# Separate landing buffers and earlier start for the weight units whose low half is formed by an accumulating DMA

A Trainium2 kernel in raw Bass, reviewed for correctness before it was run.

## The reference

~~~python
import math
import jax, jax.numpy as jnp
from jax import lax
import numpy as np
D_MODEL = 1024
BATCH = 1
SEQ = 256
DEPTH = 2
N_MIXERS = 2
HEAD_DIM = 64
N_Q_HEADS = D_MODEL // HEAD_DIM
N_KV_HEADS = N_Q_HEADS // 4
GQA_GROUP = N_Q_HEADS // N_KV_HEADS
WINDOW = 128
BLOCK = 128
REL_BUCKETS = 32
REL_MAX_DIST = 128
QKV_DIM = (N_Q_HEADS + 2 * N_KV_HEADS) * HEAD_DIM
CHUNK = 128
D_FFN_SG = 6 * D_MODEL
D_GATE = D_FFN_SG // 2
N_SG_GROUPS = 8
SG_GROUP_DIM = D_GATE // N_SG_GROUPS
N_KEYS = 128
N_EXPERTS = N_KEYS * N_KEYS
PEER_HEADS = 8
PEER_TOPK = 16
D_KEY = 256
D_HALF = D_KEY // 2
TOKEN_CHUNK = 128
NORM_EPS = 1e-6
LN_EPS = 1e-5
N_ATTN_LAYERS = (DEPTH + N_MIXERS - 1) // N_MIXERS
N_SG_LAYERS = DEPTH // N_MIXERS
kernel_name = "hybrid_swa_gmlp_peer_encoder"
def rms_norm(x, g):
    xf = x.astype(jnp.float32)
    y = xf * lax.rsqrt(jnp.mean(xf * xf, axis=-1, keepdims=True) + NORM_EPS)
    return (y * g.astype(jnp.float32)).astype(x.dtype)
def t5_bucket(rel):
    nb = REL_BUCKETS // 2
    max_exact = nb // 2
    ret = jnp.where(rel > 0, nb, 0)
    n = jnp.abs(rel)
    nf = jnp.maximum(n, 1).astype(jnp.float32)
    large = max_exact + (jnp.log(nf / max_exact) / math.log(REL_MAX_DIST / max_exact)
                         * (nb - max_exact)).astype(jnp.int32)
    large = jnp.minimum(large, nb - 1)
    return ret + jnp.where(n < max_exact, n, large)
def windowed_gqa_attention(h, w_in, w_out, sink, rel_table):
    B, S, _ = h.shape
    nb = S // BLOCK
    qkv = h @ w_in
    q, k, v = jnp.split(qkv, [N_Q_HEADS * HEAD_DIM, (N_Q_HEADS + N_KV_HEADS) * HEAD_DIM], axis=-1)
    q = q.reshape(B, nb, BLOCK, N_KV_HEADS, GQA_GROUP, HEAD_DIM) * (HEAD_DIM ** -0.5)
    k = k.reshape(B, S, N_KV_HEADS, HEAD_DIM)
    v = v.reshape(B, S, N_KV_HEADS, HEAD_DIM)
    pad = ((0, 0), (BLOCK, BLOCK), (0, 0), (0, 0))
    kp = jnp.pad(k, pad).reshape(B, nb + 2, BLOCK, N_KV_HEADS, HEAD_DIM)
    vp = jnp.pad(v, pad).reshape(B, nb + 2, BLOCK, N_KV_HEADS, HEAD_DIM)
    def band(t):
        return jnp.concatenate([t[:, :-2], t[:, 1:-1], t[:, 2:]], axis=2)
    kb, vb = band(kp), band(vp)
    qi = jnp.arange(BLOCK)[:, None]
    kj = jnp.arange(3 * BLOCK)[None, :]
    rel = kj - BLOCK - qi
    bias = rel_table[t5_bucket(rel)]
    bias = bias.astype(jnp.float32).transpose(2, 0, 1).reshape(N_KV_HEADS, GQA_GROUP, BLOCK, 3 * BLOCK)
    key_pos = (jnp.arange(nb)[:, None] - 1) * BLOCK + jnp.arange(3 * BLOCK)[None, :]
    valid = (jnp.abs(rel) <= WINDOW)[None] & ((key_pos >= 0) & (key_pos < S))[:, None, :]
    sink_f = sink.astype(jnp.float32).reshape(N_KV_HEADS, GQA_GROUP, 1, 1)
    def attend(args):
        qb, kb_, vb_, m = args
        s = jnp.einsum('bqhgd,bkhd->bhgqk', qb, kb_).astype(jnp.float32) + bias
        s = jnp.where(m, s, -jnp.inf)
        mx = jnp.maximum(jnp.max(s, axis=-1, keepdims=True), sink_f)
        p = jnp.exp(s - mx)
        denom = jnp.sum(p, axis=-1, keepdims=True) + jnp.exp(sink_f - mx)
        p = (p / denom).astype(vb_.dtype)
        return jnp.einsum('bhgqk,bkhd->bqhgd', p, vb_)
    out = lax.map(attend, (q.transpose(1, 0, 2, 3, 4, 5), kb.transpose(1, 0, 2, 3, 4),
                           vb.transpose(1, 0, 2, 3, 4), valid))
    out = out.transpose(1, 0, 2, 3, 4, 5).reshape(B, S, N_Q_HEADS * HEAD_DIM)
    return out @ w_out
def chunked_spatial_gating(h, w_in, ln_g, ln_b, w_sp, b_sp, w_out):
    B, S, _ = h.shape
    nc = S // CHUNK
    z = jax.nn.gelu(h @ w_in)
    u, v = jnp.split(z, 2, axis=-1)
    vf = v.astype(jnp.float32)
    mu = jnp.mean(vf, axis=-1, keepdims=True)
    var = jnp.mean(jnp.square(vf - mu), axis=-1, keepdims=True)
    v = ((vf - mu) * lax.rsqrt(var + LN_EPS) * ln_g.astype(jnp.float32)
         + ln_b.astype(jnp.float32)).astype(h.dtype)
    v = v.reshape(B, nc, CHUNK, N_SG_GROUPS, SG_GROUP_DIM)
    mixed = jnp.einsum('gpq,bcqgd->bcpgd', w_sp, v) + b_sp.T[None, None, :, :, None]
    gated = u * mixed.reshape(B, S, D_GATE)
    return gated @ w_out
def peer(h, w_query, sub_keys, expert_down, expert_up):
    B, S, D = h.shape
    T = B * S
    x = h.reshape(T, D)
    q = (x @ w_query).reshape(T, PEER_HEADS, 2, D_HALF)
    s = jnp.einsum('thcd,hckd->thck', q, sub_keys).astype(jnp.float32)
    s1, i1 = lax.top_k(s[:, :, 0], PEER_TOPK)
    s2, i2 = lax.top_k(s[:, :, 1], PEER_TOPK)
    cand = (s1[..., :, None] + s2[..., None, :]).reshape(T, PEER_HEADS, PEER_TOPK * PEER_TOPK)
    cidx = (i1[..., :, None] * N_KEYS + i2[..., None, :]).reshape(T, PEER_HEADS, PEER_TOPK * PEER_TOPK)
    top_s, pos = lax.top_k(cand, PEER_TOPK)
    idx = jnp.take_along_axis(cidx, pos, axis=-1)
    gate = jax.nn.softmax(top_s, axis=-1).astype(h.dtype)
    nch = T // TOKEN_CHUNK
    def experts(args):
        xc, ic, gc = args
        a = jax.nn.gelu(jnp.einsum('cd,chkd->chk', xc, expert_down[ic]))
        return jnp.einsum('chk,chkd->cd', a * gc, expert_up[ic])
    y = lax.map(experts, (x.reshape(nch, TOKEN_CHUNK, D),
                          idx.reshape(nch, TOKEN_CHUNK, PEER_HEADS, PEER_TOPK),
                          gate.reshape(nch, TOKEN_CHUNK, PEER_HEADS, PEER_TOPK)))
    return y.reshape(B, S, D)
def setup_inputs(seed: int = 0) -> dict:
    key = jax.random.key(seed)
    ks = jax.random.split(key, 20)
    nrm = jax.random.normal
    f32 = jnp.float32
    return {
        "x": nrm(ks[0], (BATCH, SEQ, D_MODEL), f32),
        "rel_table": 0.5 * nrm(ks[1], (REL_BUCKETS, N_Q_HEADS), f32),
        "mix_norm_g": 1.0 + 0.05 * nrm(ks[2], (DEPTH, D_MODEL), f32),
        "attn_w_in": nrm(ks[3], (N_ATTN_LAYERS, D_MODEL, QKV_DIM), f32) * D_MODEL ** -0.5,
        "attn_w_out": nrm(ks[4], (N_ATTN_LAYERS, N_Q_HEADS * HEAD_DIM, D_MODEL), f32) * (N_Q_HEADS * HEAD_DIM) ** -0.5,
        "attn_sink": 0.5 * nrm(ks[5], (N_ATTN_LAYERS, N_Q_HEADS), f32),
        "sg_w_in": nrm(ks[6], (N_SG_LAYERS, D_MODEL, D_FFN_SG), f32) * D_MODEL ** -0.5,
        "sg_ln_g": 1.0 + 0.05 * nrm(ks[7], (N_SG_LAYERS, D_GATE), f32),
        "sg_ln_b": 0.02 * nrm(ks[8], (N_SG_LAYERS, D_GATE), f32),
        "sg_w_spatial": nrm(ks[9], (N_SG_LAYERS, N_SG_GROUPS, CHUNK, CHUNK), f32) * CHUNK ** -0.5,
        "sg_b_spatial": 1.0 + 0.02 * nrm(ks[10], (N_SG_LAYERS, N_SG_GROUPS, CHUNK), f32),
        "sg_w_out": nrm(ks[11], (N_SG_LAYERS, D_GATE, D_MODEL), f32) * D_GATE ** -0.5,
        "ffn_norm_g": 1.0 + 0.05 * nrm(ks[12], (DEPTH, D_MODEL), f32),
        "peer_w_query": nrm(ks[13], (DEPTH, D_MODEL, PEER_HEADS * D_KEY), f32) * D_MODEL ** -0.5,
        "peer_sub_keys": nrm(ks[14], (DEPTH, PEER_HEADS, 2, N_KEYS, D_HALF), f32) * D_HALF ** -0.5,
        "peer_down": nrm(ks[15], (DEPTH, N_EXPERTS, D_MODEL), f32) * D_MODEL ** -0.5,
        "peer_up": nrm(ks[16], (DEPTH, N_EXPERTS, D_MODEL), f32) * PEER_HEADS ** -0.5,
        "final_norm_g": 1.0 + 0.05 * nrm(ks[17], (D_MODEL,), f32),
    }
def reference(x, rel_table, mix_norm_g, attn_w_in, attn_w_out, attn_sink, sg_w_in, sg_ln_g,
              sg_ln_b, sg_w_spatial, sg_b_spatial, sg_w_out, ffn_norm_g, peer_w_query,
              peer_sub_keys, peer_down, peer_up, final_norm_g):
    h = x
    for i in range(DEPTH):
        j = i // N_MIXERS
        hn = rms_norm(h, mix_norm_g[i])
        if i % N_MIXERS == 0:
            h = h + windowed_gqa_attention(hn, attn_w_in[j], attn_w_out[j], attn_sink[j], rel_table)
        else:
            h = h + chunked_spatial_gating(hn, sg_w_in[j], sg_ln_g[j], sg_ln_b[j],
                                           sg_w_spatial[j], sg_b_spatial[j], sg_w_out[j])
        h = h + peer(rms_norm(h, ffn_norm_g[i]), peer_w_query[i], peer_sub_keys[i],
                     peer_down[i], peer_up[i])
    return rms_norm(h, final_norm_g)
_drawn_inputs = setup_inputs
def setup_inputs(seed=0):
    import zlib
    import numpy as np
    out = dict(_drawn_inputs(seed))
    spreads = {}
    factors = {}
    for name, (base, spread) in spreads.items():
        noise = np.random.default_rng([zlib.crc32(name.encode()), seed]).standard_normal(out[name].shape)
        drawn = base * np.exp(spread * noise) if base else spread * noise
        out[name] = __import__('jax').numpy.asarray(drawn.astype(out[name].dtype))
    for name, factor in factors.items():
        out[name] = (out[name] * factor).astype(out[name].dtype)
    return out
~~~

## The kernel before

This version passed the check below.

Parts that the change does not touch are left out, as marked.

~~~python
from contextlib import ExitStack
import numpy as np
import concourse.bass as bass
from concourse import mybir
F32 = mybir.dt.float32
F32R = mybir.dt.float32r
BF16 = mybir.dt.bfloat16
U16 = mybir.dt.uint16
U32 = mybir.dt.uint32
ALU = mybir.AluOpType
ACT = mybir.ActivationFunctionType
AX = mybir.AxisListType
P = 128
D = 1024
T = 256
TT = T // P
KD = D // P
DEPTH = 2
HEADS, DH = 16, 64
PAIRS = HEADS // 2
KEYS = 3 * P
BUCKETS, MAX_DIST = 32, 128
FF = 3072
FT = FF // P
PH, TOPK, NK = 8, 16, 128
ITEMS = TT * PH
P1_BANKS = 4
WIDE, NARROW = 4, 4
CAND = WIDE * TOPK + (TOPK - WIDE) * NARROW
HALF = NK // 2
SLOT = 7
SLOTS_FROM = 2
FIRST_ITEMS = 3
ZERO_UNITS = 4
TURN_ORDER = (0, 2, 1, 3, 4, 6, 5, 7)
FILL = 16
START_FILL = 30
PACE_FROM = tuple(range(11, 139, 8))
G_TILES = 4
RMS_EPS, LN_EPS = 1e-6, 1e-5
MASKED = -1.0e30
LOWEST = -3.0e38
GROUP = 4
RAW = 4
SPLIT = 4
AHEAD = 2
ATTN_UNITS, SG_V_UNITS, SG_UNITS, QUERY_UNITS = 20, 24, 72, 16
MIX_UNITS = (ATTN_UNITS, SG_UNITS)
SG_LOADS = 16
MIX_P1 = (10, FT)
FIRST_HEADS = 4
MIX_OPERANDS = PAIRS + 2
# ... lines 53 to 56 left out
ROWS_OF_THREE = ((0, 6), (6, 11), (11, 16))
# ... lines 58 to 61 left out
PAIRED = ((0, 32, 4),)
# ... lines 63 to 66 left out
MOVED_GROUPS, MOVED_COLUMN = range(7, 21), 3
def moved(n):
    return n // GROUP in MOVED_GROUPS and n % GROUP == MOVED_COLUMN
def moved_until(n):
    return sum(moved(m) for m in range(n))
def paired_until(n):
# ... lines 73 to 91 left out
def build(nc, x, attn_units, sg_units, query_units, down_units, up_units, sub_keys, rel_table, bucket_map, sink,
          mix_g, final_g, ln_g, ln_b, w_spatial, b_spatial, out):
    h_kept = nc.dram_tensor("h_kept", (P, TT * D), F32, kind="Internal").ap()
    gates = [nc.dram_tensor(f"gates{n}", (NK, P, T), F32, kind="Internal").ap() for n in range(DEPTH)]
    bias_rows = nc.dram_tensor("bias_rows", (HEADS, 4 * P), F32, kind="Internal").ap()
    with ExitStack() as ctx:
        def sb(name, shape, dt=F32):
            return ctx.enter_context(nc.sbuf_tensor(name, shape, dt))
        def sem(name):
            return ctx.enter_context(nc.semaphore(name))
# ... lines 102 to 121 left out
        acts = big[:, :].rearrange("p (i t) -> p i t", t=T)
        def part(at, n):
            return big[:, at:at + n]
        HI = HALF * T
        H_COLUMN = HALF + 48
        KEYS_COLUMN = HALF + 22
        SCORES_COLUMN = NK - 22
# ... lines 129 to 167 left out
        by16 = part(o + 304, 8).bitcast(U16)
        by4 = part(o + 312, 8).bitcast(U16)
        pos2 = part(o + 320, 32).bitcast(U16).rearrange("p (s n e) -> p s n e", s=2, e=2)
        hit = part(o + 352, 256).bitcast(BF16).rearrange("p (s n k) -> p s n k", s=2, k=TOPK)
        chosen = part(o + 608, TOPK)
        doubled = part(o + 624, TOPK)
        vals = part(o + 640, 32).rearrange("p (m k) -> p m k", m=2)
        ids2 = part(o + 672, 16).bitcast(U16).rearrange("p (k e) -> p k e", e=2)
        ids = part(o + 688, 128).bitcast(U16).rearrange("p (t h k) -> p t h k", t=TT, h=PH)
        def earlier(head):
            n = TOPK * TOPK * head
            product = part(SCORES_COLUMN * T, n).rearrange("p (n k) -> p n k", n=TOPK)
            same = part(SCORES_COLUMN * T + n, n // 2).bitcast(BF16).rearrange("p (n k) -> p n k", n=TOPK)
            return product, same
        gain_row = part(HI + 10240, D)
        psum = ctx.enter_context(nc.psum_tensor("psum", [P, 8, 512], F32))
        y = [psum[:, 2 * t:2 * t + 2, :] for t in range(TT)]
        p1 = [psum[:, 4 + s, 0:T] for s in range(P1_BANKS)]
        pv = psum[:, 4, T:2 * T]
        pv_last = [psum[:, 4, T:T + P], psum[:, 6, 0:P]]
        pg = [psum[:, 6 + s, :] for s in range(2)]
        def turn_at(z, k):
            bank = ((4, 5, 6, 7) if z == 2 else (6, 7, 0, 1))[k // 2]
            return psum[:, bank, T * (k % 2):T * (k % 2) + T]
        landed = [sem(f"landed{s}") for s in range(RAW)]
        hi_done = sem("hi_done")
        lo_done = sem("lo_done")
        low_begun = sem("low_begun")
        low_moved = sem("low_moved")
        used = sem("used")
        p1_read = sem("p1_read")
# ... lines 199 to 256 left out
        out_done = sem("out_done")
        out_stored = sem("out_stored")
        unit0, p10 = [], []
        at, pt = 0, 0
        for layer in range(DEPTH):
            e = dict(mix=at, query=at + MIX_UNITS[layer])
            e["down"] = e["query"] + QUERY_UNITS
            e["up"] = e["down"] + NK
            at = e["up"] + NK
            unit0.append(e)
            p = dict(mix=pt, query=pt + MIX_P1[layer])
            p["down"] = p["query"] + QUERY_UNITS
            pt = p["down"] + NK
            p10.append(p)
        l0 = [dict(mix=0, up=MIX_OPERANDS), dict(mix=MIX_OPERANDS + NK, up=MIX_OPERANDS + NK + FT)]
        def lows(n):
            return n + 1 - sum(moved(g - e["down"]) for e in unit0 for g in range(e["down"], e["up"]) if g <= n)
        def moves(layer, n):
            return 16 * (layer * moved_until(NK) + moved_until(n + 1))
        block = ctx.enter_context(nc.Block())
        @block.sync
        def _(sp):
            def load(n, source, i=0):
                if not (isinstance(i, int) and n < RAW):
                    sp.wait_ge(lo_done, i * GROUP + lows(n - RAW))
                sp.dma_start(raw[n % RAW][:, :], source).then_inc(landed[n % RAW], 16)
            def stream(first, count, source, start=0):
                passes = count // GROUP
                if first == 0:
                    for c in range(GROUP):
                        load(c, source(0, c))
                    start = 1
                with sp.Fori(start, passes) as i:
                    for c in range(GROUP):
# ... lines 291 to 293 left out
            for t in range(TT):
                sp.dma_start(h[:, t, :], x[t * P:(t + 1) * P, :]).then_inc(x_landed[t], 16)
            sp.dma_start(table[0:BUCKETS, :], rel_table).then_inc(table_landed, 16)
            sp.dma_start(bucket_sb[0:BUCKETS + 1, :], bucket_map).then_inc(table_landed, 16)
            for layer in range(DEPTH):
                u = unit0[layer]
                stream(u["mix"], MIX_UNITS[layer], rows((attn_units, sg_units)[layer]))
                queries = rows(query_units[layer])
                for c in range(GROUP):
                    if c == 2:
                        sp.wait_ge(h_done, 4 * (2 * layer + 1))
                        sp.dma_start(h_kept, h.rearrange("p t d -> p (t d)")).then_inc(h_stored, 16)
                    load(u["query"] + c, queries(0, c))
                stream(u["query"], QUERY_UNITS, queries, 1)
                downs = rows(down_units[layer])
                def load_behind_moved(c, i):
                    n = u["down"] + c
                    slot = raw[n % RAW]
                    if c == MOVED_COLUMN:
                        sp.wait_ge(hi_done, i * GROUP + (n - RAW + 1))
                        sp.wait_ge(low_moved, i * 16 + 16 * (layer * moved_until(NK) - MOVED_GROUPS.start))
                    else:
                        at = u["down"] + GROUP * MOVED_GROUPS.start + c
                        sp.wait_ge(lo_done, i * (GROUP - 1) + (lows(at) - (GROUP - 1) * (MOVED_GROUPS.start + 1)))
                    sp.dma_start(slot[:, :], downs(i, c)).then_inc(landed[n % RAW], 16)
                with sp.Fori(0, MOVED_GROUPS.start + 1) as i:
                    for c in range(GROUP):
                        load(u["down"] + c, downs(i, c), i)
                with sp.Fori(MOVED_GROUPS.start + 1, MOVED_GROUPS.stop + 1) as i:
                    for c in range(GROUP):
                        load_behind_moved(c, i)
                with sp.Fori(MOVED_GROUPS.stop + 1, NK // GROUP) as i:
                    for c in range(GROUP):
                        n = u["down"] + c
                        sp.wait_ge(lo_done, i * GROUP + (lows(n + GROUP * MOVED_GROUPS.stop) - GROUP * (MOVED_GROUPS.stop + 1)))
                        sp.dma_start(raw[n % RAW][:, :], downs(i, c)).then_inc(landed[n % RAW], 16)
                def up_weights(c, i):
                    load(u["up"] + c, up_units[layer][:, bass.ds((i * GROUP + c) * D, D)], i)
                def up_gates(c, i):
                    sp.wait_ge(gated_up, i * GROUP + (layer * NK + c - G_TILES + 1))
                    sp.dma_start(g_t[c][:, :], gates[layer][bass.ds(i * GROUP + c, 1), :, :].rearrange("o p t -> (o p) t")
                                 ).then_inc(g_landed[c], 16)
                for c in range(GROUP):
                    up_weights(c, 0)
                sp.wait_ge(added[layer][0], 16 * PH * TOPK)
                for c in range(GROUP):
                    sp.dma_start(g_t[c][:, 0:P], gates[layer][c, :, 0:P]).then_inc(g_landed[c], 16)
                sp.wait_ge(added[layer][1], 16 * PH * TOPK)
                for c in range(GROUP):
                    sp.dma_start(g_t[c][:, P:T], gates[layer][c, :, P:T]).then_inc(g_second[c], 16)
                with sp.Fori(1, NK // GROUP) as i:
                    for c in range(GROUP):
                        up_weights(c, i)
                        up_gates(c, i)
            for q in range(2 * TT):
                t, cols = q // 2, slice(D // 2 * (q % 2), D // 2 * (q % 2) + D // 2)
                sp.wait_ge(out_done, q + 1)
                sp.dma_start(out[t * P:(t + 1) * P, cols], scaled[:, t, cols]).then_inc(out_stored, 16)
            sp.wait_ge(out_stored, 16 * 2 * TT)
        @block.gpsimd
        def _(pool):
# ... lines 355 to 379 left out
            def load_keys(layer):
                pool.dma_start(keys_t.rearrange("p n k -> p (n k)"), sub_keys[layer]).then_inc(keys_landed, 16)
            def clear(layer, chunks, at):
                for q in chunks:
                    pool.wait_ge(used, at(q))
                    pool.dma_start(gates[layer][ZERO_UNITS * q:ZERO_UNITS * q + ZERO_UNITS].rearrange("i p t -> p i t"),
                                   zeros[:, :].rearrange("p (o t) -> p o t", o=1).broadcast_to([P, ZERO_UNITS, T])
                                   ).then_inc(zeroed, 16)
            def scatter(layer):
                pool.wait_ge(zeroed, 16 * (layer + 1) * (NK // ZERO_UNITS))
                flat = bass.AP(gates[layer].tensor, 0, [[1, NK * P * T], [1, 1]])
                for m in range(ITEMS):
                    t, head = m % TT, m // TT
                    pool.wait_ge(gate_done, ITEMS * layer + m + 1)
                    pool.wait_ge(named, ITEMS * layer + m + 1)
                    if head:
                        pool.wait_ge(added[layer][t], 16 * TOPK * head)
                    for k in range(TOPK):
                        if k % 2 == 0:
                            at = PACE_FROM[m] + k // 2
                            pool.wait_ge(used, unit0[layer]["query"] + at)
                            n = at - QUERY_UNITS + 2
                            if moved(n):
                                pool.wait_ge(low_begun, moves(layer, n) // 16)
                                pool.dma_start(w_lo[(unit0[layer]["down"] + n) % SPLIT][:, :].bitcast(F32),
                                               raw[(unit0[layer]["down"] + n) % RAW][:, :], accum_op=ALU.add
                                               ).then_inc(low_moved, 16)
                        pool.indirect_dma_start(flat, bass.IndirectOffsetOnAxis(address[:, TOPK * m + k:TOPK * m + k + 1], 0),
                                                whole[:, t, head, k:k + 1], None, element_offset=P * t
                                                ).then_inc(added[layer][t], 16)
            roots()
            pool.wait_ge(bias_row_done, 1)
            pool.dma_start(bias_rows, bias_row_sb[0:HEADS, :]).then_inc(bias_stored, 16)
            pool.wait_ge(bias_stored, 16)
            for first, stop, landed_bias in ((0, FIRST_HEADS, bias_landed), (FIRST_HEADS, HEADS, bias_rest)):
                pool.dma_start(bias[:, first:stop, :],
                               bass.AP(bias_rows.tensor, first * 4 * P, [[1, P], [4 * P, stop - first], [1, KEYS]])
                               ).then_inc(landed_bias, 16)
            pool.wait_ge(used, 8)
            load_keys(0)
            pool.wait_ge(made, 7)
            for layer in range(DEPTH):
# ... lines 422 to 434 left out
                if layer == 0:
                    at = up + HALF
                    for q in range(4):
                        c = slice(q * FF // 4, (q + 1) * FF // 4)
                        for where, what in ((g_bc[:, c], ln_g[c].partition_broadcast(P)),
                                            (b_bc[:, c], ln_b[c].partition_broadcast(P)),
                                            (wsp.rearrange("p j q -> p (j q)")[:, c],
                                             w_spatial.rearrange("p j q -> p (j q)")[:, c])):
                            pool.wait_ge(used, at)
                            pool.dma_start(where, what).then_inc(sg_landed, 16)
                            at += 3
                    for q in range(4):
                        c = slice(q * FF // 4, (q + 1) * FF // 4)
                        pool.wait_ge(used, at)
                        pool.dma_start(bsp.rearrange("p j q -> p (j q)")[:, c], b_spatial[c].partition_broadcast(P)
                                       ).then_inc(sg_landed, 16)
                        at += 3
                    pool.wait_ge(used, up + KEYS_COLUMN + 16 * NK // T)
                    load_keys(1)
                for t in range(TT):
                    pool.wait_ge(used, up + H_COLUMN + (t + 1) * (D // T))
                    pool.dma_start(h[:, t, :], h_kept[:, t * D:(t + 1) * D]).then_inc(h_landed, 16)
                if layer:
                    pool.dma_start(gain_row, final_g.partition_broadcast(P)).then_inc(gain_landed, 16)
            roots()
        @block.scalar
        def _(act):
            def split_hi(n, i=0, group=GROUP):
                turns = group // RAW
                act.wait_ge(landed[n % RAW], i * (16 * turns) + 16 * (n // RAW + 1))
                if not (isinstance(i, int) and n < SPLIT):
                    act.wait_ge(used, i * group + (n - SPLIT + 1))
                act.copy(w_hi[n % SPLIT][:, :], raw[n % RAW][:, :]).then_inc(hi_done, 1)
            def squares_first(z):
                if z == 0:
                    act.wait_ge(x_landed[0], 16)
                else:
                    act.wait_ge(h_done, 4 * (z - 1) + 2)
                act.activation(scaled[:, 0, :], h[:, 0, :], ACT.Square, scale=D ** -0.5, accum_out=stat[:, 2, 0:1]
                               ).then_inc(sq_done, 1)
            def squares_second(z):
                if z == 0:
                    act.wait_ge(x_landed[1], 16)
                else:
                    act.wait_ge(h_done, 4 * (z - 1) + 3)
                act.activation(scaled[:, 1, 0:D // 2], h[:, 1, 0:D // 2], ACT.Square, scale=D ** -0.5,
                               accum_out=stat[:, 2, 1:2]).then_inc(sq_done, 1)
            def norm_parts(z):
                for at, k in enumerate(TURN_ORDER):
                    act.wait_ge(turned, 4 * z + k // 2 + 1)
                    if at > 1:
                        act.wait_ge(xl_done, KD * z + at - 1)
                    act.activation(x_hi[:, k, :], turn_at(z, k), ACT.Copy, scale=gains[:, z, k:k + 1]).then_inc(xh_done, 1)
            act.preload_act_table(ACT.Exp)
            squares_first(0)
            squares_second(0)
            split_hi(0)
            act.wait_ge(bias_row_pe, 1)
            act.copy(bias_row_sb[0:HEADS, :], psum[0:HEADS, 4, :]).then_inc(bias_row_done, 1)
            act.wait_ge(const_landed, 32)
            for layer in range(DEPTH):
                u, p = unit0[layer], p10[layer]
                norm_parts(2 * layer)
                if layer == 0:
                    split_hi(1)
                    for j in range(2):
                        split_hi(j + AHEAD)
                        act.wait_ge(used, j + 1)
                        act.copy(k_t[:, j, :], p1[0]).then_inc(p1_read, 1)
                    split_hi(2 + AHEAD)
                    split_hi(3 + AHEAD)
                    act.wait_ge(used, 4)
                    for t in range(TT):
                        act.copy(v_at[:, t, :], pg[t][:, 0:256]).then_inc(v_read, 1)
                    def take_queries(j, unit, i=0):
                        act.wait_ge(used, i * GROUP + (unit + 1))
                        if j or not isinstance(i, int):
                            act.wait_ge(sc_done, i * 2 + j)
                        act.copy(q_back, p1[0].rearrange("p (b q) -> p b q", b=2)).then_inc(p1_read, 1)
                    def exponentials_of(j, b, i=0):
                        act.wait_ge(nm_done, i * 4 + (2 * j + b + 1))
# ... lines 516 to 531 left out
                    def pair(j, i=0):
# ... lines 533 to 545 left out
                        if uw:
                            act.wait_ge(used, i * GROUP + (uw + 1))
                        act.copy(l_hi[0][:, :], pv).then_inc(l_hi_done, 1)
                    def take_last(j, b):
                        act.wait_ge(pt_done, 2 * j + b + 1)
                        act.wait_ge(pv_done, PAIRS - 2 if j == PAIRS - 2 else PAIRS - 1 + b)
                        act.copy(prob_t[b][:, :, ::-1], psum[:, 5, :].rearrange("p (n q) -> p n q", n=4)
                                 ).then_inc(pt_read, 1)
                    def last_hi(j, b):
                        act.wait_ge(pv_done, PAIRS - 2 + 2 * (j - (PAIRS - 2)) + b + 1)
                        act.copy(l_hi[0][:, b * P:b * P + P], pv_last[b]).then_inc(l_hi_done, 1)
                    pair(0)
                    pair(1)
# ... lines 559 to 574 left out
                else:
                    def v_column(c):
                        act.wait_ge(used, u["mix"] + 4 * c + 4)
                        for t in range(TT):
                            act.activation(v_sg[:, t, 512 * c:512 * c + 512], psum[:, 2 * (c % 2) + t, :], ACT.Gelu_apprx_tanh
# ... lines 580 to 588 left out
                    split_hi(m + 3)
                    def take_u(j, unit, i=0):
                        act.wait_ge(used, i * GROUP + (u["mix"] + unit + 1))
                        if not (j < 2 and isinstance(i, int)):
                            act.wait_ge(gated_done, i * 2 + (j - 1))
                        act.activation(u_t[j % 2], p1[j % 2], ACT.Gelu_apprx_tanh).then_inc(p1_read, 1)
                    def take_gated(j, i=0):
                        act.wait_ge(gated_done, i * 2 + (j + 1))
                        if not (j < 2 and isinstance(i, int)):
                            act.wait_ge(used, i * GROUP + (u["mix"] + sg_o(j - 2) + 1))
                        act.copy(l_hi[j % 2][:, :], gated[j % 2]).then_inc(l_hi_done, 1)
                    def tile(j, i=0):
                        if not (j == 1 and isinstance(i, int)):
# ... lines 602 to 631 left out
                def take_scores(c):
                    act.wait_ge(s_done, QUERY_UNITS * layer + c + 1)
                    if c == 0:
                        act.wait_ge(h_stored, 16 * (layer + 1))
                    act.copy(scores.rearrange("p (h t) n -> p t h n", t=TT)[:, :, c // 2, NK * (c % 2):NK * (c % 2) + NK],
                             pg[c % 2][:, 0:T].rearrange("p (t n) -> p t n", t=TT)).then_inc(s_read, 1)
                for c in range(QUERY_UNITS):
                    split_hi(u["query"] + c + AHEAD)
                    act.wait_ge(used, u["query"] + c + 1)
                    half = T if c else 0
                    act.copy(q_p[c % 2], psum[:, 4 + c % 2, half:half + T]).then_inc(p1_read, 1)
                    if c:
                        take_scores(c - 1)
                    if c == 0:
                        act.preload_act_table(ACT.Exp)
                    if c == 5:
                        exponentials(0)
                    if c == 6:
                        names(0)
                    if c == 12:
                        exponentials(1)
                    if c == 13:
                        names(1)
                def evict(n):
                    act.wait_ge(used, u["down"] + n + 1)
                    half = T if paired(n) else 0
                    act.copy(acts[:, n, :], psum[:, 4 + n % P1_BANKS, half:half + T]).then_inc(p1_read, 1)
                def begin_low(n):
                    s = u["down"] + n
                    act.wait_ge(landed[s % RAW], 16 * (s // RAW + 1))
                    act.wait_ge(used, s - SPLIT + 1)
                    act.activation(w_lo[s % SPLIT][:, :], raw[s % RAW][:, :], ACT.Copy, scale=-1.0).then_inc(low_begun, 1)
                searched = SLOTS_FROM + SLOT * (ITEMS - FIRST_ITEMS + 1)
                for n in range(searched):
                    split_hi(u["down"] + n + AHEAD)
                    if moved(n + AHEAD + 1):
                        begin_low(n + AHEAD + 1)
                    item = (n - SLOTS_FROM) // SLOT + FIRST_ITEMS - 1
                    if n >= SLOTS_FROM and (n - SLOTS_FROM) % SLOT == 1:
                        names(item)
                    evict(n)
                    if n == 0:
                        take_scores(QUERY_UNITS - 1)
                    if n >= SLOTS_FROM and (n - SLOTS_FROM) % SLOT == 0:
                        exponentials(item)
                def operand_hi(n, i=0):
                    act.wait_ge(gated_up, i * GROUP + (NK * layer + n + 1))
                    act.wait_ge(used, i * GROUP + (u["up"] + n - 3))
                    act.copy(l_hi[n % GROUP][:, :].rearrange("p (o t) -> p o t", o=1),
                             acts[:, bass.ds(i * GROUP + n, 1), :]).then_inc(l_hi_done, 1)
                def activated(n, count, i=0):
                    a = big[:, bass.ds(i * (GROUP * T) + n * T, count * T)]
                    act.activation(a, a, ACT.Gelu_apprx_tanh).then_inc(act_done, 1)
                def first_operand_hi(n):
                    act.wait_ge(gated_first, GROUP * layer + n + 1)
                    act.copy(l_hi[n][:, 0:P], acts[:, n, 0:P]).then_inc(l_hi_first, 1)
                for n in range(searched, NK):
                    if n == SCORES_COLUMN:
# ... lines 690 to 698 left out
                    if n == searched + 1:
                        act.wait_ge(p1_read, p["down"] + 2 * GROUP)
                        act.wait_ge(summed, paired_until(NK) * layer + paired_until(2 * GROUP))
                        activated(0, 2 * GROUP)
# ... lines 703 to 706 left out
                for n in range(GROUP):
                    act.wait_ge(gated_up, NK * layer + n + 1)
                    act.copy(l_hi[n][:, P:T], acts[:, n, P:T]).then_inc(l_hi_done, 1)
                split_hi(u["up"] + 4)
                operand_hi(4)
                split_hi(u["up"] + 5)
                act.wait_ge(p1_read, p["down"] + NK)
                act.wait_ge(summed, paired_until(NK) * (layer + 1))
                with act.Fori(1, NK // GROUP - 1) as i:
# ... lines 716 to 731 left out
        def _(dve):
# ... lines 733 to 736 left out
            def split_lo(n, i=0, group=GROUP):
                dve.wait_ge(hi_done, i * group + (n + 1))
                dve.tensor_tensor(w_lo[n % SPLIT][:, :], raw[n % RAW][:, :], w_hi[n % SPLIT][:, :].bitcast(F32),
                                  ALU.subtract).then_inc(lo_done, 1)
            def split_lo_halves(n):
                dve.wait_ge(hi_done, n + 1)
                for b in range(2):
                    c = slice(D // 2 * b, D // 2 * b + D // 2)
                    ins = dve.tensor_tensor(w_lo[n % SPLIT][:, c], raw[n % RAW][:, c], w_hi[n % SPLIT][:, c].bitcast(F32),
                                            ALU.subtract)
                ins.then_inc(lo_done, 1)
            def split_lo_half(n, b):
                dve.wait_ge(hi_done, n + 1)
                c = slice(D // 2 * b, D // 2 * b + D // 2)
                ins = dve.tensor_tensor(w_lo[n % SPLIT][:, c], raw[n % RAW][:, c], w_hi[n % SPLIT][:, c].bitcast(F32), ALU.subtract)
                if b:
                    ins.then_inc(lo_done, 1)
            def halves(t):
                return [(t, slice(D // 2 * b, D // 2 * b + D // 2)) for b in range(2)]
            def norm_first(z):
                dve.wait_ge(sq_done, 2 * z + 1)
                dve.tensor_scalar(stat[:, 0, 0:1], stat[:, 2, 0:1], RMS_EPS, None, ALU.add).then_inc(ms_done, 1)
            def norm_second(z):
                step(dve.tensor_tensor_reduce(scaled[:, 1, D // 2:], h[:, 1, D // 2:], h[:, 1, D // 2:], 1.0 / D, 0.0,
                                              ALU.mult, ALU.add, stat[:, 6, 1:2]))
                dve.wait_ge(sq_done, 2 * z + 2)
                dve.scalar_tensor_tensor(out=stat[:, 0, 1:2], in0=stat[:, 2, 1:2], scalar=RMS_EPS, in1=stat[:, 6, 1:2],
                                         op0=ALU.add, op1=ALU.add).then_inc(ms_done, 1)
            def rooted(z, t):
                dve.wait_ge(rstd_done, 2 * z + (1 if z > 2 else 0) + t + 1)
            def norm(z):
                norm_first(z)
# ... lines 769 to 780 left out
            def norm_parts(z):
                for at, k in enumerate(TURN_ORDER):
                    dve.wait_ge(xh_done, KD * z + at + 1)
                    dve.scalar_tensor_tensor(out=x_lo[:, k, :], in0=turn_at(z, k), scalar=gains[:, z, k:k + 1],
                                             in1=x_hi[:, k, :].bitcast(F32), op0=ALU.mult, op1=ALU.subtract
                                             ).then_inc(xl_done, 1)
            def residual(n, t, last_unit):
                for b, (t, cols) in enumerate(halves(t)):
# ... lines 789 to 791 left out
                    else:
                        dve.wait_ge(used, last_unit)
                    dve.tensor_tensor(h[:, t, cols], psum[:, q, :], h[:, t, cols], ALU.add).then_inc(h_done, 1)
                dve.wait_ge(h_done, 4 * n + 2 * t + 2)
            for t in range(TT):
                dve.wait_ge(x_landed[t], 16)
            dve.wait_ge(made, 7)
            for layer in range(DEPTH):
# ... lines 800 to 1154 left out
                def sum_of(n):
                    dve.wait_ge(p1_read, p["down"] + n + 1)
                    dve.tensor_tensor(acts[:, n, :], p1[n % P1_BANKS], acts[:, n, :], ALU.add).then_inc(summed, 1)
                def low(n):
                    if n and paired(n - 1):
# ... lines 1160 to 1301 left out
                norm_second(z)
                if layer < DEPTH - 1:
                    split_lo(u["up"] + NK + 1)
                    rooted(z, 1)
                    to_scaled(1)
                else:
                    rooted(z, 1)
                    to_out(1)
        @block.tensor
        def _(pe):
            def three(out_ap, hi_s, lo_s, hi_m, lo_m, start, stop):
                pe.matmul(out_ap, hi_s, hi_m, start=start, stop=False)
                pe.matmul(out_ap, hi_s, lo_m, start=False, stop=False)
                return pe.matmul(out_ap, lo_s, hi_m, start=False, stop=stop)
            def low_ready(n, i=0):
                for layer, e in enumerate(unit0):
                    if e["down"] <= n < e["up"] and moved(n - e["down"]):
                        pe.wait_ge(hi_done, n + 1)
                        pe.wait_ge(low_moved, moves(layer, n - e["down"]))
                        return
                pe.wait_ge(lo_done, i * GROUP + lows(n))
            def transposed(n, bank, read, i=0, group=GROUP, norm=None, amid=None):
                s = n % SPLIT
                low_ready(n, i)
                if read is not None:
                    pe.wait_ge(p1_read, read)
                for at, k in enumerate(TURN_ORDER):
                    if norm is not None:
                        pe.wait_ge(xl_done, KD * norm + at + 1)
                    if amid and at == 3:
                        amid()
                    w = slice(k * P, k * P + P)
                    ins = three(p1[bank], w_hi[s][:, w], w_lo[s][:, w], x_hi[:, k, :], x_lo[:, k, :], at == 0, at == KD - 1)
                ins.then_inc(used, 1)
            def pairs(n, bank, read, i):
                s = n % SPLIT
                pe.wait_ge(hi_done, i * GROUP + (n + 1))
                pe.wait_ge(p1_read, read)
                for k in range(KD):
# ... lines 1341 to 1343 left out
                for k in range(KD):
                    ins = pe.matmul(p1[bank], w_lo[s][:, k * P:k * P + P], x_hi[:, k, :], start=False, stop=k == KD - 1)
                ins.then_inc(used, 1)
            def tile_rows(n, s_l, t, first, last):
                s = n % SPLIT
                tok = slice(t * P, t * P + P)
# ... lines 1350 to 1355 left out
                return ins
            def rows(n, s_l, operands, first, last, i=0, group=GROUP):
                low_ready(n, i)
                pe.wait_ge(l_lo_done, operands)
                tile_rows(n, s_l, 0, first, last)
                tile_rows(n, s_l, 1, first, last).then_inc(used, 1)
            def fill(bank):
                for k in range(FILL):
# ... lines 1364 to 1382 left out
            for layer in range(DEPTH):
                u, p = unit0[layer], p10[layer]
                norm_turn(2 * layer)
                if layer == 0:
                    transposed(0, 0, None, norm=0)
                    transposed(1, 0, 1)
                    for n in (2, 3):
                        pe.wait_ge(lo_done, n + 1)
                        for kk in range(4):
                            k = 4 * (n - 2) + kk
                            c = slice(256 * kk, 256 * kk + 256)
                            for t in range(TT):
                                tok = slice(t * P, t * P + P)
                                ins = three(pg[t][:, 0:256], x_hi[:, k, tok], x_lo[:, k, tok], w_hi[n][:, c], w_lo[n][:, c],
                                            k == 0, k == KD - 1)
                        ins.then_inc(used, 1)
                    transposed(4, 0, 2)
                    pe.wait_ge(v_read, TT)
# ... lines 1401 to 1454 left out
                    def last_rows(n, t, operands, last):
                        pe.wait_ge(l_lo_done, operands)
                        ins = tile_rows(n, 0, t, False, last)
                        if t:
                            ins.then_inc(used, 1)
                    scores_of(7)
                    turn(6, 0)
                    pe.wait_ge(lo_done, 18)
                    last_rows(17, 0, PAIRS - 2, False)
                    last_values(6, 0)
# ... lines 1465 to 1468 left out
                    turn(7, 0)
                    pe.wait_ge(lo_done, 19)
                    last_rows(18, 0, PAIRS - 1, False)
                    last_values(7, 0)
                    turn(7, 1)
                    last_rows(18, 1, PAIRS, False)
                    last_values(7, 1)
                    pe.wait_ge(lo_done, 20)
                    last_rows(19, 0, PAIRS + 1, True)
                    last_rows(19, 1, PAIRS + 2, True)
                else:
                    def v_columns(i):
                        for c in range(2):
                            for n in range(4):
                                s = (u["mix"] + 4 * c + n) % SPLIT
                                pe.wait_ge(lo_done, i * 8 + lows(u["mix"] + 4 * c + n))
                                for kk in range(2):
                                    k = 2 * n + kk
                                    pe.wait_ge(xl_done, KD * 2 + TURN_ORDER.index(k) + 1)
                                    col = slice(512 * kk, 512 * kk + 512)
                                    for t in range(TT):
                                        tok = slice(t * P, t * P + P)
                                        ins = three(psum[:, 2 * c + t, :], x_hi[:, k, tok], x_lo[:, k, tok],
                                                    w_hi[s][:, col], w_lo[s][:, col], k == 0, k == KD - 1)
                                ins.then_inc(used, 1)
                            if c == 0 and not isinstance(i, int):
                                pe.wait_ge(zv_read, i * 4)
# ... lines 1496 to 1597 left out
def kernel(x, rel_table, mix_norm_g, attn_w_in, attn_w_out, attn_sink, sg_w_in, sg_ln_g, sg_ln_b, sg_w_spatial,
# ... lines 1599 to 1643 left out
    for name, a in arrays.items():
        given["in_" + name] = np.ascontiguousarray(a)
        aps[name] = nc.dram_tensor("in_" + name, a.shape, F32, kind="ExternalInput").ap()
    out = nc.dram_tensor("out", (T, D), F32, kind="ExternalOutput").ap()
# ... lines 1648 to 1654 left out
~~~

## The change

In the expert down phase, every fourth weight unit of groups 7 to 20 gets its low half from a ScalarE negated copy followed by an accumulating DMA, which spares VectorE. The change lands those units in two alternating buffers, `raw_aside`, taken from activation columns that are not yet written. Their slow accumulate then no longer holds up the ordinary `raw` slots. The negated copy and the accumulate also start about one unit earlier, and the counting helper `moves` now takes a global unit number, as `lows` already did.

~~~diff
--- before.py
+++ after.py
@@ -179,8 +179,9 @@
             product = part(SCORES_COLUMN * T, n).rearrange("p (n k) -> p n k", n=TOPK)
             same = part(SCORES_COLUMN * T + n, n // 2).bitcast(BF16).rearrange("p (n k) -> p n k", n=TOPK)
             return product, same
         gain_row = part(HI + 10240, D)
+        raw_aside = [part(HI + 8192 + D * s, D) for s in range(2)]
         psum = ctx.enter_context(nc.psum_tensor("psum", [P, 8, 512], F32))
         y = [psum[:, 2 * t:2 * t + 2, :] for t in range(TT)]
         p1 = [psum[:, 4 + s, 0:T] for s in range(P1_BANKS)]
         pv = psum[:, 4, T:2 * T]
@@ -268,12 +269,19 @@
             p["down"] = p["query"] + QUERY_UNITS
             pt = p["down"] + NK
             p10.append(p)
         l0 = [dict(mix=0, up=MIX_OPERANDS), dict(mix=MIX_OPERANDS + NK, up=MIX_OPERANDS + NK + FT)]
-        def lows(n):
-            return n + 1 - sum(moved(g - e["down"]) for e in unit0 for g in range(e["down"], e["up"]) if g <= n)
-        def moves(layer, n):
-            return 16 * (layer * moved_until(NK) + moved_until(n + 1))
+        down_of = {e["down"] + n: (layer, n) for layer, e in enumerate(unit0) for n in range(NK)}
+        def is_moved(unit):
+            return unit in down_of and moved(down_of[unit][1])
+        def lows(unit):
+            return unit + 1 - sum(is_moved(v) for v in range(unit + 1))
+        def moves(unit):
+            return sum(is_moved(v) for v in range(unit + 1))
+        def raw_of(unit):
+            if is_moved(unit):
+                return raw_aside[moves(unit) % 2]
+            return raw[unit % RAW][:, :]
         block = ctx.enter_context(nc.Block())
         @block.sync
         def _(sp):
             def load(n, source, i=0):
@@ -305,28 +313,25 @@
                         sp.dma_start(h_kept, h.rearrange("p t d -> p (t d)")).then_inc(h_stored, 16)
                     load(u["query"] + c, queries(0, c))
                 stream(u["query"], QUERY_UNITS, queries, 1)
                 downs = rows(down_units[layer])
-                def load_behind_moved(c, i):
-                    n = u["down"] + c
-                    slot = raw[n % RAW]
-                    if c == MOVED_COLUMN:
-                        sp.wait_ge(hi_done, i * GROUP + (n - RAW + 1))
-                        sp.wait_ge(low_moved, i * 16 + 16 * (layer * moved_until(NK) - MOVED_GROUPS.start))
-                    else:
-                        at = u["down"] + GROUP * MOVED_GROUPS.start + c
-                        sp.wait_ge(lo_done, i * (GROUP - 1) + (lows(at) - (GROUP - 1) * (MOVED_GROUPS.start + 1)))
-                    sp.dma_start(slot[:, :], downs(i, c)).then_inc(landed[n % RAW], 16)
-                with sp.Fori(0, MOVED_GROUPS.start + 1) as i:
+                first, stop = MOVED_GROUPS.start, MOVED_GROUPS.stop + 1
+                with sp.Fori(0, first) as i:
                     for c in range(GROUP):
                         load(u["down"] + c, downs(i, c), i)
-                with sp.Fori(MOVED_GROUPS.start + 1, MOVED_GROUPS.stop + 1) as i:
-                    for c in range(GROUP):
-                        load_behind_moved(c, i)
-                with sp.Fori(MOVED_GROUPS.stop + 1, NK // GROUP) as i:
+                for n in range(GROUP * first, GROUP * stop):
+                    unit = u["down"] + n
+                    if moved(n):
+                        if moved(n - 2 * GROUP):
+                            sp.wait_ge(hi_done, unit - 2 * GROUP + 1)
+                            sp.wait_ge(low_moved, 16 * moves(unit - 2 * GROUP))
+                    else:
+                        sp.wait_ge(lo_done, lows(unit - RAW))
+                    sp.dma_start(raw_of(unit), down_units[layer][n]).then_inc(landed[unit % RAW], 16)
+                with sp.Fori(stop, NK // GROUP) as i:
                     for c in range(GROUP):
                         n = u["down"] + c
-                        sp.wait_ge(lo_done, i * GROUP + (lows(n + GROUP * MOVED_GROUPS.stop) - GROUP * (MOVED_GROUPS.stop + 1)))
+                        sp.wait_ge(lo_done, i * GROUP + (lows(n + GROUP * (stop - 1)) - GROUP * stop))
                         sp.dma_start(raw[n % RAW][:, :], downs(i, c)).then_inc(landed[n % RAW], 16)
                 def up_weights(c, i):
                     load(u["up"] + c, up_units[layer][:, bass.ds((i * GROUP + c) * D, D)], i)
                 def up_gates(c, i):
@@ -394,17 +399,16 @@
                     pool.wait_ge(named, ITEMS * layer + m + 1)
                     if head:
                         pool.wait_ge(added[layer][t], 16 * TOPK * head)
                     for k in range(TOPK):
+                        at = unit0[layer]["query"] + PACE_FROM[m] + k // 2
                         if k % 2 == 0:
-                            at = PACE_FROM[m] + k // 2
-                            pool.wait_ge(used, unit0[layer]["query"] + at)
-                            n = at - QUERY_UNITS + 2
-                            if moved(n):
-                                pool.wait_ge(low_begun, moves(layer, n) // 16)
-                                pool.dma_start(w_lo[(unit0[layer]["down"] + n) % SPLIT][:, :].bitcast(F32),
-                                               raw[(unit0[layer]["down"] + n) % RAW][:, :], accum_op=ALU.add
-                                               ).then_inc(low_moved, 16)
+                            pool.wait_ge(used, at)
+                        elif is_moved(at + SPLIT - 1):
+                            unit = at + SPLIT - 1
+                            pool.wait_ge(low_begun, moves(unit))
+                            pool.dma_start(w_lo[unit % SPLIT][:, :].bitcast(F32), raw_of(unit), accum_op=ALU.add
+                                           ).then_inc(low_moved, 16)
                         pool.indirect_dma_start(flat, bass.IndirectOffsetOnAxis(address[:, TOPK * m + k:TOPK * m + k + 1], 0),
                                                 whole[:, t, head, k:k + 1], None, element_offset=P * t
                                                 ).then_inc(added[layer][t], 16)
             roots()
@@ -463,9 +467,9 @@
                 turns = group // RAW
                 act.wait_ge(landed[n % RAW], i * (16 * turns) + 16 * (n // RAW + 1))
                 if not (isinstance(i, int) and n < SPLIT):
                     act.wait_ge(used, i * group + (n - SPLIT + 1))
-                act.copy(w_hi[n % SPLIT][:, :], raw[n % RAW][:, :]).then_inc(hi_done, 1)
+                act.copy(w_hi[n % SPLIT][:, :], raw_of(n)).then_inc(hi_done, 1)
             def squares_first(z):
                 if z == 0:
                     act.wait_ge(x_landed[0], 16)
                 else:
@@ -655,22 +659,21 @@
                 def evict(n):
                     act.wait_ge(used, u["down"] + n + 1)
                     half = T if paired(n) else 0
                     act.copy(acts[:, n, :], psum[:, 4 + n % P1_BANKS, half:half + T]).then_inc(p1_read, 1)
-                def begin_low(n):
-                    s = u["down"] + n
-                    act.wait_ge(landed[s % RAW], 16 * (s // RAW + 1))
-                    act.wait_ge(used, s - SPLIT + 1)
-                    act.activation(w_lo[s % SPLIT][:, :], raw[s % RAW][:, :], ACT.Copy, scale=-1.0).then_inc(low_begun, 1)
+                def begin_low(unit):
+                    act.wait_ge(landed[unit % RAW], 16 * (unit // RAW + 1))
+                    act.wait_ge(used, unit - SPLIT + 1)
+                    act.activation(w_lo[unit % SPLIT][:, :], raw_of(unit), ACT.Copy, scale=-1.0).then_inc(low_begun, 1)
                 searched = SLOTS_FROM + SLOT * (ITEMS - FIRST_ITEMS + 1)
                 for n in range(searched):
                     split_hi(u["down"] + n + AHEAD)
-                    if moved(n + AHEAD + 1):
-                        begin_low(n + AHEAD + 1)
                     item = (n - SLOTS_FROM) // SLOT + FIRST_ITEMS - 1
                     if n >= SLOTS_FROM and (n - SLOTS_FROM) % SLOT == 1:
                         names(item)
                     evict(n)
+                    if moved(n + SPLIT):
+                        begin_low(u["down"] + n + SPLIT)
                     if n == 0:
                         take_scores(QUERY_UNITS - 1)
                     if n >= SLOTS_FROM and (n - SLOTS_FROM) % SLOT == 0:
                         exponentials(item)
@@ -1313,14 +1316,13 @@
                 pe.matmul(out_ap, hi_s, hi_m, start=start, stop=False)
                 pe.matmul(out_ap, hi_s, lo_m, start=False, stop=False)
                 return pe.matmul(out_ap, lo_s, hi_m, start=False, stop=stop)
             def low_ready(n, i=0):
-                for layer, e in enumerate(unit0):
-                    if e["down"] <= n < e["up"] and moved(n - e["down"]):
-                        pe.wait_ge(hi_done, n + 1)
-                        pe.wait_ge(low_moved, moves(layer, n - e["down"]))
-                        return
-                pe.wait_ge(lo_done, i * GROUP + lows(n))
+                if is_moved(n):
+                    pe.wait_ge(hi_done, n + 1)
+                    pe.wait_ge(low_moved, 16 * moves(n))
+                else:
+                    pe.wait_ge(lo_done, i * GROUP + lows(n))
             def transposed(n, bank, read, i=0, group=GROUP, norm=None, amid=None):
                 s = n % SPLIT
                 low_ready(n, i)
                 if read is not None:
~~~

## The check

The check is the build for the chip, then a run in the instruction-level simulator with its race detector on. The run must end, and the outputs must be finite and agree with the reference within bounds. The ways it can end:

A. it passes
B. a data race: two accesses to the same memory (SBUF, PSUM or DRAM) that nothing orders, a PSUM bank conflict among them
C. a semaphore race: a wait that different increments can meet, or an increment or clear that is not ordered with a wait and can change what the wait sees
D. deadlock or hang: instructions wait on each other for ever, whether the build finds the cycle, the simulator stops, or the run times out
E. NaN or inf turns up in an output or on the way
F. wrong values: finite, but they differ from the reference by more than the check allows
G. a read of memory that was never written or still holds another tile's data, or an access out of bounds
H. the build refuses the kernel: no space, an operand or instruction that the hardware rules do not allow, or a check of the builder such as low-precision accumulation
I. the chip stops the program with an error

## The review, before the run

Numbers used: the down phase starts at unit 36 (layer 0) and 380 (layer 1), both multiples of 4. Moved units are n = 31, 35, ..., 83, fourteen per layer, all on `landed[3]`.

**`raw_aside` space.** `HI + 8192` is column 96 of `acts`, and the two buffers cover columns 96 to 103. `gain_row` starts at column 104, keys cover 86 to 93, and scores appear to start at 106. `evict(96)` waits for `used` past n = 96. PE's unit 83 has by then waited `low_moved`, so the last reader is finished. Earlier tenants are ordered through `used`, `hi_done` and `lo_done`. Part of the layout is not shown, so a small risk remains.

**`raw_aside` reuse.** Unit n shares a buffer with n-8. SP waits `hi_done` for n-8 and `low_moved >= 16 * moves(unit - 2 * GROUP)`. `begin_low` precedes `split_hi` of the same unit in ACT order, so all three readers are covered. Parity carries across layers (14 moves).

**Pool pace.** `at` covers query+11 to query+138 once per odd k, so `at + 3` meets each moved unit exactly once. `begin_low(unit)` waits `used >= unit - 3`, which equals `at`, so Pool and ACT agree. U = 31 is served by item 4, whose `names` runs at ACT step 17. No cycle found.

**`low_moved`.** `begin_low` of the next moved unit waits for PE's use of the previous one, which itself waited for that accumulate. Only one accumulate is in flight at a time. Safe.

**`w_lo` slot 3.** The negated copy follows `used >= unit - 3`, and the accumulate follows `low_begun`. Safe.

**Ordinary slots.** `lows(unit - RAW)` gives the right count. For n = 87 it means split_lo of 82, and `raw[3]` was last used by n = 27. The tail loop formula is equivalent to the old one.

**`landed[3]`, the least trusted place.** Previously n = 31 was loaded inside `Fori(0, MOVED_GROUPS.start + 1)`, where `load` waited for the low split of n = 27. Now the guard is `if moved(n - 2 * GROUP)`. For n = 31 that tests n = 23, which is not moved, so the DMA has no wait of its own.

SP program order gives only the wait made for n = 30: `lo_done >= lows` of n = 26. That implies `split_hi` of 26, which ACT runs at step 24. The landing of 27 is first observed by `split_hi` of 27 at step 25. Nothing shown makes the low split of 26 depend on step 25.

The DMAs for n = 27 (unit 63) and n = 31 (unit 67) can therefore both be in flight on `landed[3]`. They write different memory, so there is no direct overwrite. But ACT waits `landed[3] >= 256` for unit 63, starting from 240, and unit 67's 16 increments can help meet it. ACT could then read `raw[3]` before unit 63 has fully landed. Layer 1 repeats this with units 407 and 411 at value 1632.

The Trainium skill's DMA page states that two DMAs in flight on one semaphore let a wait pass before the earlier one has fully landed, and that issuing on the same queue does not order completion. The private buffer removed the data reason to wait, but the shared counter still needed the order.

Later pairs are ordered. The load of n = 35 follows the low split of 30, hence `split_hi(30)` at step 28, which comes after `begin_low(31)` at step 27 waited for 31's landing. The same argument covers 39 to 83, and 87 after 83.

**Shapes and numerics.** `down_units[layer][n]` should be [128, 1024]; the host layout is not visible. The low-half arithmetic is unchanged.

In practice n = 27 probably lands about three units earlier, so values would likely be right. An ordering check need not depend on that timing. A pass requires the detector to treat same-queue DMAs as completing in order.

Chances: A 24%, B 10%, C 56%, D 3%, E 1%, F 2%, G 1%, H 3%, I 0%.

Forecast: C.

## The result

The version failed with a semaphore race.

~~~text
SemaphoreRace: SP (I-215) increments semaphore 103:landed3 from 256 to 272 and is not ordered after Activation (I-3636)'s wait for it >= 256, which can be met by SP (I-206) (incremented it to 256) and also by this update: on hardware the wait may pass after either.
~~~

## The repair

A later version passed the same check. Against the failing version:

~~~diff
--- before.py
+++ after.py
@@ -315,20 +315,20 @@
                 stream(u["query"], QUERY_UNITS, queries, 1)
                 downs = rows(down_units[layer])
                 first, stop = MOVED_GROUPS.start, MOVED_GROUPS.stop + 1
                 with sp.Fori(0, first) as i:
                     for c in range(GROUP):
                         load(u["down"] + c, downs(i, c), i)
                 for n in range(GROUP * first, GROUP * stop):
                     unit = u["down"] + n
                     if moved(n):
+                        sp.wait_ge(hi_done, unit - RAW + 1)
                         if moved(n - 2 * GROUP):
-                            sp.wait_ge(hi_done, unit - 2 * GROUP + 1)
                             sp.wait_ge(low_moved, 16 * moves(unit - 2 * GROUP))
                     else:
                         sp.wait_ge(lo_done, lows(unit - RAW))
                     sp.dma_start(raw_of(unit), down_units[layer][n]).then_inc(landed[unit % RAW], 16)
                 with sp.Fori(stop, NK // GROUP) as i:
                     for c in range(GROUP):
                         n = u["down"] + c
                         sp.wait_ge(lo_done, i * GROUP + (lows(n + GROUP * (stop - 1)) - GROUP * stop))
                         sp.dma_start(raw[n % RAW][:, :], downs(i, c)).then_inc(landed[n % RAW], 16)
~~~

## Why

The fault is the load of the first moved unit in the unrolled loop on SP. That unit increments `landed[3]` but waits for nothing of its own:

`if moved(n):` / `if moved(n - 2 * GROUP):` / `sp.wait_ge(hi_done, unit - 2 * GROUP + 1)`

The loop runs from n = 28, because `first` is 7. The first moved n is 31. For it `moved(n - 2 * GROUP)` asks about n = 23, which lies in group 5, outside `MOVED_GROUPS`. Both waits are skipped and the DMA is issued at once.

The down phase of layer 0 begins at unit 36, so n = 27 is unit 63 and n = 31 is unit 67. Both have remainder 3 by `RAW`. Unit 63 is the sixteenth unit on `landed[3]` and raises it to 16 * 16 = 256. Unit 67 raises it to 272. These are the values in the message.

ACT's wait for 256 on that semaphore is the one in `split_hi(63)`: `16 * (n // RAW + 1)` with n = 63. It belongs to step 25 of the `searched` loop, since `AHEAD` is 2.

SP's last wait before the load of unit 67 is the one for n = 30, `sp.wait_ge(lo_done, lows(unit - RAW))`. It asks for 63 low splits, units 0 to 62. That implies `split_hi(62)` at ACT's step 24 and says nothing of step 25. Unit 67's DMA may therefore be in flight while unit 63's is too, and its increments may help to meet the wait for 256.

In the old kernel n = 31 was loaded inside `Fori(0, MOVED_GROUPS.start + 1)`. There `load` waited on `lo_done` for the unit four earlier, so the low split of unit 63 came first. The change ended that loop one group sooner. Giving the moved units `raw_aside` removed the data reason for the wait, but the semaphore stayed shared with ordinary units.

The repair puts `sp.wait_ge(hi_done, unit - RAW + 1)` in front of every moved load. For unit 67 it asks for 64. `split_hi` runs on one engine in unit order, so 64 means that the copy of unit 63 is done and its wait has passed. Only unit 63's own increments can then meet 256. This is a real ordering and not merely a way to quiet the check. The same line covers units 407 and 411 in layer 1.

The deleted `sp.wait_ge(hi_done, unit - 2 * GROUP + 1)` is implied by the new line, which asks for four more. The `low_moved` wait under the inner `if` protects the reuse of `raw_aside` and is untouched. It has nothing to do with the fault.

The message names one race. For later moved units the failing text gave a weaker order, and n = 35, which tests n = 27, skipped both waits too. The load of n = 35 follows `split_hi` of n = 30, hence `begin_low` of n = 31, but by the printed lines it need not follow `split_hi` of n = 31, which waits for the same value again. Whether that alone would be flagged is not run. The repair closes it for moved loads. For n = 87, the ordinary load behind the last moved unit, the printed lines leave it as it was, and the repaired version passes. VectorE lines that are left out might add order there.

## On a chip

It can do harm on a chip. The Trainium skill's page "DMA: Bandwidth & Descriptors" says that when two DMAs in flight share one semaphore, a wait can pass before the earlier one has landed, with stale data measured on trn2. Here ACT could build `w_hi` for unit 63 from words of `raw[3]` that had not arrived; no chip run of this kernel is shown, and the earlier issue of unit 63 probably makes the window narrow.

## The review in hindsight

The review was right in the letter, the pair of units and the value. The deciding step was to evaluate the guard for its first member: "For n = 31 that tests n = 23, which is not moved, so the DMA has no wait of its own." It then worked out what SP's last wait proves, `split_hi` of 26 at step 24, and set that against step 25, where the landing of 27 is first observed.

One step is looser than it looks. "Later pairs are ordered" rests on `begin_low` having waited for the landing of n = 31, but `split_hi` of n = 31 waits on `landed[3]` for the same value one step after the `split_hi(30)` used in the argument. Since ACT has already seen that value, data is safe, but the review did not list that second wait; by the printed lines n = 87 keeps the same pattern in the repaired version, which passes. It did not change the forecast.

## What to carry to other kernels

When some transfers move to private buffers but keep a shared completion semaphore, the wait that guarded the old buffer may also have kept the counter in order. For each increment, check that the previous wait on that semaphore has passed, or that the increments it counts are already known to have landed, before the next DMA is issued, even if the two write different memory. Evaluate each guard for the first members of its range, where "the one before last" may not exist and the wait may disappear.
